# A change to a kernel

A Trainium2 kernel in raw Bass. Each change is traced through the code before it is run; then its result is given, and at the end why.

## The inputs

From the reference program:

~~~python
D_MODEL = 1024
BATCH = 1
SEQ = 256
DEPTH = 2
HEAD_DIM = 64
D_MIX = D_MODEL
A_WIDTH = D_MIX // 4
A_GROUPS = A_WIDTH // HEAD_DIM
CHUNK = 128
B_WIDTH = D_MIX // 2
B_HEADS = B_WIDTH // HEAD_DIM
DILATED_PATTERNS = ((128, 1), (512, 4), (2048, 16))
C_WIDTH = D_MIX - A_WIDTH - B_WIDTH
C_HEADS = C_WIDTH // HEAD_DIM
RET_CHUNK = 128
ROPE_BASE = 10000.0
IN_COLS = 2 * A_WIDTH + 3 * B_WIDTH + 4 * C_WIDTH
N_GROUPS = 4
EXPERTS_PER_GROUP = 4
N_EXPERTS = N_GROUPS * EXPERTS_PER_GROUP
TOP_K_INNER = 2
EXPERT_HIDDEN = D_MODEL // 2
EPS = 1e-6
kernel_name = 'hybrid_gmlp_dilated_retention_hmoe'
_drawn_inputs = setup_inputs
def setup_inputs(seed: int = 0) -> dict:
    key = jax.random.key(seed)
    ks = jax.random.split(key, 20)
    L, D = DEPTH, D_MODEL
    def nrm(k, shape, scale):
        return scale * jax.random.normal(k, shape, jnp.float32)
    return {
        'x': nrm(ks[0], (BATCH, SEQ, D), 1.0),
        'norm1': 1.0 + nrm(ks[1], (L, D), 0.05),
        'w_in': nrm(ks[2], (L, D, IN_COLS), D ** -0.5),
        'a_ln_g': 1.0 + nrm(ks[3], (L, A_WIDTH), 0.05),
        'a_ln_b': nrm(ks[4], (L, A_WIDTH), 0.02),
        'a_ws': nrm(ks[5], (L, A_GROUPS, CHUNK, CHUNK), CHUNK ** -0.5),
        'a_bs': 1.0 + nrm(ks[6], (L, A_GROUPS, CHUNK), 0.1),
        'ret_gn': 1.0 + nrm(ks[7], (L, C_WIDTH), 0.05),
        'w_out': nrm(ks[8], (L, D_MIX, D), D_MIX ** -0.5),
        'norm2': 1.0 + nrm(ks[9], (L, D), 0.05),
        'router_g': nrm(ks[10], (L, D, N_GROUPS), D ** -0.5),
        'router_gb': nrm(ks[11], (L, N_GROUPS), 0.01),
        'router_e': nrm(ks[12], (L, D, N_EXPERTS), D ** -0.5),
        'router_eb': nrm(ks[13], (L, N_EXPERTS), 0.01),
        'w_gate': nrm(ks[14], (L, N_EXPERTS, D, EXPERT_HIDDEN), D ** -0.5),
        'w_up': nrm(ks[15], (L, N_EXPERTS, D, EXPERT_HIDDEN), D ** -0.5),
        'w_down': nrm(ks[16], (L, N_EXPERTS, EXPERT_HIDDEN, D), EXPERT_HIDDEN ** -0.5),
        'final_norm': 1.0 + nrm(ks[17], (D,), 0.05),
    }
def setup_inputs(seed=0):
    import zlib
    import numpy as np
    out = dict(_drawn_inputs(seed))
    spreads = {}
    factors = {'a_ln_b': 4.402, 'router_gb': 2.902}
    for name, (base, spread) in spreads.items():
        noise = np.random.default_rng([zlib.crc32(name.encode()), seed]).standard_normal(out[name].shape)
        drawn = base * np.exp(spread * noise) if base else spread * noise
        out[name] = jnp.asarray(drawn.astype(out[name].dtype))
    for name, factor in factors.items():
        out[name] = (out[name] * factor).astype(out[name].dtype)
    return out
~~~

## The kernel

This version passes the check below. Parts that the changes do not touch are left out, as marked.

~~~python
import numpy as np
import concourse.bass as bass
from concourse import mybir
from contextlib import ExitStack
F32 = mybir.dt.float32
F32R = mybir.dt.float32r
I32 = mybir.dt.int32
U32 = mybir.dt.uint32
ALU = mybir.AluOpType
ACT = mybir.ActivationFunctionType
AX = mybir.AxisListType
P = 128
D = 1024
SEQ = 256
DEPTH = 2
T = SEQ // P
DC = D // P
HD = 64
COLS = 512
HID = D // 2
HC = HID // P
A_W, B_W, C_W = D // 4, D // 2, D // 4
GROUPS, PER_GROUP = 4, 4
EXPERTS = GROUPS * PER_GROUP
PAIRS = EXPERTS // 2
SLOTS = P // 2
GROUP = 4
GROUP_SLOTS = GROUP * P
HALF_SLOTS = GROUP_SLOTS // 2
GATHER_IN = {0: (0, 1), GROUP - 1: (1, 0), GROUP + 1: (1, 1)}
# ... lines 31 to 37 stand in the diff
GELU_CUBE = 0.044715
CONST_PARTS = [("ident", P), ("ones", P), ("logc", 3 * P), ("decay", 4 * 2 * P), ("cos", SEQ), ("sin", SEQ),
               ("before", P), ("slot", SLOTS), ("index", EXPERTS), ("causal", P)]
CONST_AT, _n = {}, 0
for _name, _w in CONST_PARTS:
    CONST_AT[_name] = (_n, _n + _w)
    _n += _w
CONST_COLS = _n
CONST_FIRST = 2 * P
def constant_table():
    c = np.zeros((P, CONST_COLS), np.float32)
    def put(name, v):
        a, b = CONST_AT[name]
        c[:, a:b] = v.reshape(P, b - a)
    i = np.arange(P)
    put("ident", np.eye(P))
    def logc(t, s):
        d = t[:, None] - s[None, :]
        n = ((d >= 0) & (d <= 128)) * 1.0 + ((d >= 0) & (d % 4 == 0)) + ((d >= 0) & (d % 16 == 0))
        return np.where(n > 0, np.log(np.maximum(n, 1)), NEG)
    put("logc", np.concatenate([logc(i, i), logc(i + P, np.arange(SEQ))], 1))
    g = 1.0 - 2.0 ** (-5.0 - np.arange(4))
    dist = np.concatenate([i[None, :] - i[:, None], P + i[None, :] - i[:, None]], 1)
    put("decay", np.where(dist[:, None, :] >= 0, g[None, :, None] ** np.maximum(dist, 0)[:, None, :], 0) * HD ** -0.5)
# ... lines 62 to 72 left out
class Signal:
    def __init__(self, sem, turn, start=0):
        self.sem, self.turn, self.start = sem, turn, start
    def at(self, i, k):
        return i * self.turn + (k + self.start)
    def item(self, g0, i, k):
        return g0 * self.turn + (i * self.turn + k + self.start)
    def group(self, g0, q, k):
        return (g0 >> 2) * self.turn + (q * self.turn + k + self.start)
def hybrid_trunk(nc, x_in, norm1, w_in, a_ln_g, a_ln_b, a_ws, a_bs, ret_gn, w_out, norm2, router_g, router_gb,
                 router_e, router_eb, w_gate, w_up, w_down, final_norm, table, out):
    ctx = ExitStack()
    with ctx:
# ... lines 86 to 99 left out
        piece_hi = [over("piece_hi0", [P, DC, COLS], gate_a_at + 4 * 2 * DC * SEQ)]
# ... lines 101 to 104 left out
        lo_homes = [over(f"piece_lo{s}", [P, DC, COLS], at) for s, at in
                    enumerate((up_at, up_at + 4 * DC * COLS, down_at, down_at + 4 * DC * COLS))]
# ... lines 107 to 115 left out
        piece_hi.append(over("piece_hi1", [P, DC, COLS], nc.sbuf_base - 4 * DC * GROUP_SLOTS))
# ... lines 117 to 121 left out
        at = 0
# ... lines 123 to 191 left out
        psum = ctx.enter_context(nc.psum_tensor("psum", [P, 8, 512], F32))
# ... lines 193 to 204 left out
        squared, summed = signal("squared", 1 + 2 * T), signal("summed", 1)
# ... lines 206 to 245 left out
        scattered, x_added = signal("scattered", 4), signal("x_added", 4, 3)
# ... lines 247 to 259 left out
        PIECE_AFTER = {ZA: BQ + 1, CQK: BK + 1, CVG: ZA + 1, BV: CVG + 1}
        PIECE_COL = {BQ: 2 * A_W, BK: 2 * A_W + B_W, CQK: 2 * A_W + 3 * B_W, ZA: 0, BV: 2 * A_W + 2 * B_W,
                     CVG: 2 * A_W + 3 * B_W + 2 * C_W}
        SPLIT = {BK: 0, ZA: 1, CQK: 2, CVG: 3, BV: 4, 6: 5, 7: 6}
        HI_BUFFER = {BK: 1, ZA: 0, CQK: 1, CVG: 0, BV: 1, 6: 0, 7: 1}
        HI_AFTER = {CQK: BK + 1, CVG: ZA + 1, BV: CQK + 1, 6: CVG + 1, 7: BV + 1}
        def gather_out(q, b, c):
            if (q, b) == (0, 0):
                return psum[:, 4 + c // 2, c % 2 * HALF_SLOTS:(c % 2 + 1) * HALF_SLOTS]
            return psum[:, GATHER_BANKS[q, b][c % 4], 0:HALF_SLOTS]
        def gathered_count(b, c):
            return b * DC + c + 1
        def half_slots(b):
            return slice(b * HALF_SLOTS, (b + 1) * HALF_SLOTS)
        def tokens_ready(eng, g0, q, b, c):
            if (q, b) == (0, 0):
                eng.wait_ge(xT_ready.sem, xT_ready.group(g0, q, c + 1))
            elif c % 2 == 0:
                eng.wait_ge(xT_ready.sem, xT_ready.group(g0, q, b * DC + c + 2))
            elif q == 0:
                eng.wait_ge(xT_ready_d.sem, xT_ready_d.group(g0, q, c + 1))
            else:
                eng.wait_ge(xT_ready_d.sem, xT_ready_d.group(g0, q, b * DC // 2 + c // 2 + 1))
        def piece_arrived(eng, l, j):
# ... lines 284 to 290 stand in the diff
        def _(sp):
            x_tiles = x_in.rearrange("b (t p) d -> p (b t) d", p=P)
            for t in range(T):
                sp.dma_start(x[:, t], x_tiles[:, t]).then_inc(x_loaded[t].sem, 16)
            for l in range(DEPTH):
                first = 0 if l == 0 else sp.value_load(items[0:1, 1:2], min_val=0, max_val=4 * PAIRS * DEPTH)
                def load_piece(j, src):
                    if l == 0 and j < 4:
                        pass
                    elif j < 2:
                        sp.wait_ge(upped.sem, upped.at(first, 0))
                    elif j < 4:
                        sp.wait_ge(downed.sem, downed.at(first, 0))
                    else:
                        sp.wait_ge(projected.sem, projected.at(l, j - 3))
                    settle(sp)
                    if j == BQ:
                        for b in range(2):
                            half = slice(None), slice(4 * b, 4 * b + 4), slice(None)
                            sp.dma_start(piece[j][half], src[half]).then_inc(bq_loaded[b].sem, 16)
                        return
                    sp.dma_start(piece[j], src).then_inc(piece_loaded[j].sem, 16)
                def load_halves(dst, src, loaded, used, g, q, back=0, quarter=None):
                    quarters = dst.shape[2] // 4
# ... lines 315 to 330 left out
                for j in range(6):
                    load_piece(j, w_in_p[bass.ds(l, 1), :, :, PIECE_COL[j]:PIECE_COL[j] + COLS]
# ... lines 333 to 335 left out
                for n in range(2):
# ... lines 337 to 342 left out
                    load_piece(6 + n, w_out_p[bass.ds(l, 1), :, :, n * COLS:(n + 1) * COLS]
# ... lines 344 to 347 left out
                load_experts(up_w, up_d, up_loaded, upped, first, l * PAIRS, 1)
                sp.wait_ge(attended.sem, attended.at(l, 2))
                settle(sp)
                load_experts(gate_w[0], gate_d, gate_loaded[0], None, None, l * PAIRS)
                load_experts(gate_w[1], gate_d, gate_loaded[1], None, None, l * PAIRS + 1, experts=(0,))
                for n in range(2):
                    sp.wait_ge(out_done.sem, out_done.at(l, T + n + 1))
                    settle(sp)
                    load_experts(down_w, down_d, down_loaded, None, None, l * PAIRS, experts=(n,))
                    if n == 0:
                        load_experts(gate_w[1], gate_d, gate_loaded[1], None, None, l * PAIRS + 1, experts=(1,))
                sp.wait_ge(items_ready.sem, items_ready.at(l, 1))
                settle(sp)
                last = sp.value_load(items[0:1, 1:2], min_val=PAIRS, max_val=4 * PAIRS * DEPTH)
                def pair(g):
                    return sp.snap((g & (PAIRS - 1)) + l * PAIRS)
# ... lines 364 to 369 left out
                load_gate(first + 2, 0)
                load_up(first + 1)
                load_down(first + 1)
                load_gate(first + 3, 1)
                load_up(first + 2)
                load_down(first + 2)
                load_up(first + 3, quarter=up_last)
                load_down(first + 3, quarter=down_last)
                with sp.Fori(first + 4, last, 4) as g0:
# ... lines 379 to 386 left out
            for n in range(2):
                for t in range(T):
                    sp.wait_ge(out_ready[t].sem, n + 1)
                    sp.dma_start(out_t[:, t, n * COLS:(n + 1) * COLS], h[:, t, n * COLS:(n + 1) * COLS]).then_inc(out_stored[t].sem, 16)
# ... lines 391 to 393 left out
        def _(pool):
# ... lines 395 to 407 left out
            for l in range(DEPTH):
# ... lines 409 to 419 left out
                if l == DEPTH - 1:
# ... lines 421 to 423 left out
            pool.wait_ge(decayed.sem, decayed.at(DEPTH - 1, 1))
            pool.dma_start(C("decay"), final_norm.rearrange("(a n) -> a n", a=1).to_broadcast([P, D])).then_inc(final_loaded.sem, 16)
        @block.scalar
        def _(act):
            act.dma_start(const[:, 0:CONST_FIRST], table[:, 0:CONST_FIRST]).then_inc(ident_loaded.sem, 16)
            def square(t, dst):
                act.activation(dst[:], x[:, t, :], ACT.Square, accum_out=sumsq[:, t:t + 1]).then_inc(squared.sem, 1)
            act.wait_ge(last_zeroed.sem, 1)
            act.activation(tables[:], last_f[:], ACT.Tanh)
            for l in range(DEPTH):
                first = 0 if l == 0 else act.value_load(items[0:1, 1:2], min_val=0, max_val=4 * PAIRS * DEPTH)
# ... lines 435 to 459 left out
                        ins = act.activation(scores[:, j, P:3 * P], scores[:, j, P:3 * P], ACT.Exp,
                                             bias=nmax[:, k, 4 + j:5 + j], scale=-1.0, accum_out=denom[:, k, 4 + j:5 + j])
                    if j == 3:
                        ins.then_inc(exped.sem, 1)
                def copy_probs(k):
                    act.wait_ge(probs_turned.sem, probs_turned.at(l, k + 1))
                    for b in (range(3) if k == 0 else (0, 2)):
                        ins = act.activation(probsT[:, k, b].rearrange("p j t -> p (j t)"), psum[:, 4 + b, :], ACT.Copy)
                    ins.then_inc(probs_copied_a.sem, 1)
                last_half = slice(None), slice(DC // 2, DC)
                act.wait_ge(gain1_loaded.sem, gain1_loaded.at(l, 16))
                for b in range(2):
                    act.wait_ge(turned.sem, turned.at(l, b + 1))
                    for c in range(4 * b, 4 * b + 4):
                        ins = act.activation(hT_first[:, c, 0:P], psum[:, 4 + b, (c % 4) * P:(c % 4 + 1) * P], ACT.Copy, scale=gain1[:, c:c + 1])
                    ins.then_inc(turn_copied_a.sem, 1)
                act.wait_ge(turn_copied_d.sem, turn_copied_d.at(l, 2))
                act.wait_ge(turn_copied_a.sem, turn_copied_a.at(l, 2))
                first_half = slice(None), slice(0, DC // 2)
                act.activation(hT_parts[0][last_half], hT_first[last_half], ACT.Copy).then_inc(hT_hi_ready.sem, 1)
                act.wait_ge(bq_loaded[1].sem, bq_loaded[1].at(l, 16))
                act.activation(piece_hi[0][last_half], piece[BQ][last_half], ACT.Copy).then_inc(bq_hi_ready.sem, 1)
                act.activation(hT_parts[0][first_half], hT_first[first_half], ACT.Copy).then_inc(hT_hi_ready.sem, 1)
                split_hi(BK)
# ... lines 484 to 490 stand in the diff
                split_hi(ZA)
                act.wait_ge(rstd_in_ready.sem, rstd_in_ready.at(l, 1))
                copy_tokens_of(BK, 0)
                split_hi(CQK)
                copy_piece(ZA, za[:, 0, :], rstd_in[:, 0:1])
                act.wait_ge(proj_copied_d.sem, proj_copied_d.at(l, ZA + 1))
                act.wait_ge(proj_copied_a.sem, proj_copied_a.at(l, ZA))
                act.activation(work0[:], za.rearrange("p t n -> p (t n)"), ACT.Square).then_inc(gelu_squared.sem, 1)
                exps(0)
                act.wait_ge(gelu_arg.sem, gelu_arg.at(l, 1))
                act.activation(work1[:], work0[:], ACT.Tanh, scale=GELU_CUBE * float(np.sqrt(2.0 / np.pi))).then_inc(gelu_tanh.sem, 1)
                split_hi(CVG)
                copy_tokens_of(CQK, 1)
                copy_probs(0)
                act.wait_ge(tokens_turned.sem, tokens_turned.at(l, 2))
                act.activation(qkc.rearrange("p c t -> p (c t)"), psum[:, PIECE_BANK[CQK]:PIECE_BANK[CQK] + 2, :].rearrange("p b n -> p (b n)"),
                               ACT.Copy).then_inc(proj_copied_a.sem, 1)
                split_hi(BV)
                def mixed_hi(dst, bank):
                    act.activation(dst, psum[:, bank, :].rearrange("p (c t) -> p c t", c=2), ACT.Copy).then_inc(hT_hi_ready.sem, 1)
                def mixed_hi_tiles(chunks, bank):
                    act.activation(mix[0][:, :, chunks, :], psum[:, bank, :].rearrange("p (c t q) -> p t c q", c=2, t=T),
                                   ACT.Copy).then_inc(hT_hi_ready.sem, 1)
# ... lines 514 to 532 left out
                def round_mixed(t, n):
                    half = slice(n * COLS, (n + 1) * COLS)
                    act.activation(x_hi[:, t, :, n * SLOTS:(n + 1) * SLOTS], x[:, t, half].rearrange("p (q c) -> p c q", c=DC),
                                   ACT.Copy).then_inc(x_hi_ready.sem, 1)
                for t in range(T):
                    for n in range(2):
                        half = slice(n * COLS, (n + 1) * COLS)
                        act.wait_ge(x_mixed.sem, x_mixed.at(l, 2 * t + n + 1))
                        act.activation(work1[:, half], x[:, t, half], ACT.Square, accum_out=half_sums[:, t, n:n + 1]).then_inc(squared.sem, 1)
# ... lines 542 to 548 left out
                last = act.alloc_register(f"act_last{l}")
                def copy_pick(g0, i):
                    act.wait_ge(pick_turned.sem, pick_turned.item(g0, i, 1))
                    act.activation(slot_scales[:, i % 2, :], psum[:, 5, 0:2], ACT.Copy)
                    act.activation(pickT[:, i % 2].rearrange("p t n -> p (t n)"), psum[:, 4, 0:SEQ], ACT.Copy).then_inc(pickT_ready.sem, 1)
                def copy_tokens(g0, q, b, chunks=range(DC)):
                    first = (q, b) == (0, 0)
                    for c in chunks if first else chunks[::2]:
                        act.wait_ge(gathered.sem, gathered.group(g0, q, gathered_count(b, c | 1 if first else c)))
                        act.activation(xT[:, c, half_slots(b)], gather_out(q, b, c), ACT.Copy,
                                       scale=gain2[:, c:c + 1]).then_inc(xT_ready.sem, 1 if first else 2)
                def item(g0, i):
                    act.wait_ge(pickT_ready.sem, pickT_ready.item(g0, i, 1))
                    act.wait_ge(gated.sem, gated.item(g0, i, 2))
                    act.activation(sig, psum[:, 0, :], ACT.Tanh, scale=slot_scales[:, i % 2, 0:1]).then_inc(gate_tanh.sem, 1)
                    if i == 0:
                        copy_tokens(g0, *GATHER_IN[i], range(0, DC // 2))
                    act.wait_ge(he_turned.sem, he_turned.item(g0, i, 1))
                    act.activation(heT.rearrange("p c n -> p (c n)"), psum[:, 0, :], ACT.Copy).then_inc(heT_ready.sem, 1)
                    if i in GATHER_IN:
                        copy_tokens(g0, *GATHER_IN[i], range(DC // 2 if i == 0 else 0, DC))
                    if i < PAIRS - 1:
                        copy_pick(g0, i + 1)
                    for n, summed_up in ((0, y_summed.item(g0, i, 1)), (1, downed.item(g0, i, 2))):
                        act.wait_ge((y_summed, downed)[n].sem, summed_up)
                        act.activation(y_hi[:, n * COLS:(n + 1) * COLS], psum[:, 2 + n, :], ACT.Copy).then_inc(y_hi_ready.sem, 1)
                act.reg_mov(last, 4 * PAIRS * DEPTH)
                with act.Fori(first, last, PAIRS) as g0:
                    copy_tokens(g0, 0, 0)
                    copy_pick(g0, 0)
                    for i in range(PAIRS):
                        item(g0, i)
                        if i == 0:
# ... lines 582 to 591 stand in the diff
            act.wait_ge(last_rstd.sem, 1)
            for n in range(2):
                half = slice(n * COLS, (n + 1) * COLS)
                act.activation(h[:, 0, half], work1[:, half], ACT.Copy, scale=rstd[:, 0:1]).then_inc(out_ready[0].sem, 1)
        @block.tensor
        def _(pe):
            for used in (gated, upped, downed, pick_turned):
                for _ in range(used.start):
                    pe.nop().then_inc(used.sem, 1)
            ident = C("ident")
            pe.wait_ge(ident_loaded.sem, 16)
            pe.wait_ge(range_zeroed.sem, 1)
            for l in range(DEPTH):
                prev = 0 if l == 0 else pe.value_load(items[0:1, 1:2], min_val=0, max_val=4 * PAIRS * DEPTH)
                def turn(src, t, bank):
                    for b in range(2):
                        for c in range(4 * b, 4 * b + 4):
                            ins = pe.transpose(psum[:, bank + b, (c % 4) * P:(c % 4 + 1) * P], src[:, t, c::DC], ident)
                        ins.then_inc(turned.sem, 1)
                def three_products(j, o, t, wait=False, between=None, chunks=range(DC)):
                    w = piece_hi[HI_BUFFER[j]], piece_lo[j]
                    parts = ((0, 0), (1, 0), (0, 1))
                    for c in chunks:
                        if between is not None and c == DC // 2:
# ... lines 616 to 699 left out
                                cols = slice((2 * j + k) * HD, (2 * j + k + 1) * HD)
                                o = psum[k * HD:(k + 1) * HD, 4 + j // 2, (j % 2) * SEQ:(j % 2 + 1) * SEQ]
                                if tile == 0:
                                    pe.matmul(o.rearrange("p (b t) -> p b t", b=2), vb[:, 0, cols], probsT[:, b, 0:2, 2 * k + j % 2, :],
                                              start=True, stop=False)
                                else:
                                    ins = pe.matmul(o[:, P:SEQ], vb[:, 1, cols], probsT[:, b, 2, 2 * k + j % 2, :], start=False, stop=True)
                    ins.then_inc(attended.sem, 1)
                def turn_mix(first, bank):
                    for c in range(2):
                        for t in range(T):
                            k = 2 * c + t
                            ins = pe.transpose(psum[:, bank, k * P:(k + 1) * P], h[:, t, (first + c) * P:(first + c + 1) * P], ident)
                    ins.then_inc(turned.sem, 1)
                def retain():
                    pe.wait_ge(decayed.sem, decayed.at(l, 1))
                    for j in range(4):
                        v = slice(j * HD, (j + 1) * HD)
                        pe.matmul(psum[:, 2, j * HD:(j + 1) * HD], decay_first[:, j, 0:P], vgc[:, 0, v], start=True, stop=True)
                        o = psum[:, 2, (4 + j) * HD:(5 + j) * HD]
                        pe.matmul(o, decay_first[:, j, P:SEQ], vgc[:, 0, v], start=True, stop=False)
                        ins = pe.matmul(o, decay_last[:, j, :], vgc[:, 1, v], start=False, stop=True)
                    ins.then_inc(retained.sem, 1)
                for t in range(T):
# ... lines 724 to 730 stand in the diff
                for g in range(4):
                    ins = pe.transpose(psum[:, 7, g * P:(g + 1) * P], ws[:, g, :], ident)
                ins.then_inc(ws_turned.sem, 1)
                project(BK)
                pe.wait_ge(ws_masked.sem, ws_masked.at(l, 1))
                project(ZA, lambda: turn_tokens(0, 6))
                score(0)
                project(CQK)
                turn_probs(0)
                turn_tokens(1, PIECE_BANK[CQK])
                def spatial():
                    pe.wait_ge(vn_ready.sem, vn_ready.at(l, 1))
                    for g in range(4):
                        ins = pe.matmul(psum[:, 7, :].rearrange("p (t n) -> p t n", t=T)[:, :, g * HD:(g + 1) * HD], wsT[:, g, :],
                                        za[:, :, A_W + g * HD:A_W + (g + 1) * HD], start=True, stop=True)
                    ins.then_inc(spatial_done.sem, 1)
                project(CVG, spatial, lambda: score(1))
                pe.wait_ge(rotated.sem, rotated.at(l, 1))
                pe.wait_ge(masked.sem, masked.at(l, 16))
                for c in range(2):
                    for tile in range(2):
                        for j in range(2):
                            rows = slice(HD * j, HD * (j + 1))
                            q, kk = rot[rows, c, :], rot[rows, 2 + c, :]
# ... lines 755 to 795 left out
                pe.matmul(psum[:, 0, 32:32 + EXPERTS], C("before"), asg[:, 0, :], start=True, stop=True).then_inc(first_ranked.sem, 1)
                turn_mixed(1)
                last = pe.alloc_register(f"pe_last{l}")
                def rank_rest(g0):
                    pe.wait_ge(assigned.sem, assigned.at(l, T))
                    pe.matmul(psum[:, 0, 48:48 + EXPERTS], C("before"), asg[:, 1, :], start=True, stop=False)
                    pe.matmul(psum[:, 0, 48:48 + EXPERTS], C("ones"), asg[:, 0, :], start=False, stop=True).then_inc(ranked.sem, PAIRS // 2)
                def count_tokens(g0):
                    pe.matmul(psum[:, 2, 0:EXPERTS], C("ones"), asg[:, 0, :], start=True, stop=False)
                    pe.matmul(psum[:, 2, 0:EXPERTS], C("ones"), asg[:, 1, :], start=False, stop=True).then_inc(ranked.sem, PAIRS // 2)
                def gather_first(g0):
                    experts = slice(0, GROUP)
                    pe.wait_ge(x_added.sem, x_added.item(g0, 0, 0))
# ... lines 809 to 811 left out
                    route(1).then_inc(second_routed.sem, PAIRS)
# ... lines 813 to 822 left out
                    for _ in range(WARM):
# ... lines 824 to 833 left out
                def gather(g0, i, chunks=range(DC)):
                    q, b = GATHER_IN[i]
                    experts = slice(b * GROUP, (b + 1) * GROUP)
                    for c in chunks:
                        if c == 0:
                            pe.wait_ge(pickT_ready.sem, pickT_ready.item(g0, i, 1))
                        if c == 3 and i > 0:
                            pe.wait_ge(heT_ready.sem, heT_ready.item(g0, i, 1))
# ... lines 842 to 860 left out
                def scatter_last(g0, i):
                    for n in range(2):
                        for part, ready in ((y_hi, y_hi_ready), (y_lo, y_lo_ready)):
                            pe.wait_ge(ready.sem, ready.item(g0, i, n + 1))
                            for t in range(T):
                                if part is y_hi:
                                    pe.wait_ge(x_added.sem, x_added.item(g0, i, t - 1))
                                ins = pe.matmul(psum[:, added_bank(i, n, t), :], pickT[:, i % 2, t, :], part[:, n * COLS:(n + 1) * COLS],
                                                start=(part is y_hi), stop=(part is y_lo))
                                if part is y_lo:
                                    ins.then_inc(scattered.sem, 1)
                def scatter(g0, i, halves=(0, 1)):
                    for n in halves:
                        pe.wait_ge(y_hi_ready.sem, y_hi_ready.item(g0, i, n + 1))
                        pe.wait_ge(y_lo_ready.sem, y_lo_ready.item(g0, i, n + 1))
                        for t in range(T):
                            pe.wait_ge(x_added.sem, x_added.item(g0, i, 2 * n + t - 1))
                            for part in (y_hi, y_lo):
                                ins = pe.matmul(psum[:, added_bank(i, n, t), :], pickT[:, i % 2, t, :], part[:, n * COLS:(n + 1) * COLS],
                                                start=(part is y_hi), stop=(part is y_lo))
                            ins.then_inc(scattered.sem, 1)
                def item(g0, i):
# ... lines 883 to 909 left out
                    pe.wait_ge(he_ready.sem, he_ready.item(g0, i, 1))
# ... lines 911 to 915 left out
                    pe.wait_ge(pickT_ready.sem, pickT_ready.item(g0, i, 1))
# ... lines 917 to 920 left out
                    if i < PAIRS - 1:
                        turn_pick(g0, i + 1)
                    pe.wait_ge(heT_ready.sem, heT_ready.item(g0, i, 1))
                    def down_part(n, chunks):
                        for c in chunks:
                            for e in range(2):
                                ins = pe.matmul(psum[e * SLOTS:(e + 1) * SLOTS, 2 + n, :], heT[:, c, e * SLOTS:(e + 1) * SLOTS],
                                                down_w[:, e, c, n * COLS:(n + 1) * COLS], start=(c == 0), stop=(c == HC - 1))
# ... lines 929 to 932 left out
                    pe.wait_ge(y_lo_ready.sem, y_lo_ready.item(g0, i, -1))
                    down_part(0, (0, 1))
                    pe.wait_ge(y_lo_ready.sem, y_lo_ready.item(g0, i, 0))
# ... lines 936 to 946 left out
                pe.reg_mov(last, 4 * PAIRS * DEPTH)
                with pe.Fori(prev, last, PAIRS) as g0:
                    gather_first(g0)
                    for i in range(PAIRS):
                        item(g0, i)
                        if i == 0:
                            pe.wait_ge(items_ready.sem, items_ready.at(l, 1))
                            pe.reg_load(last, items[0:1, 1:2])
                    scatter_last(g0, PAIRS - 1)
        @block.vector
        def _(dve):
            V = nc.vector
            def inverse_roots(m, link, first=0):
                part = slice(None), slice(first, m)
                link(V.tensor_scalar(guess_bits[part], meansq[part].bitcast(I32), -0.5, ROOT_MAGIC, ALU.mult, ALU.add))
                y0 = guess_bits[part].bitcast(F32)
                for n in range(3):
                    link(V.scalar_tensor_tensor(newton[part], y0, -0.5, meansq[part], ALU.mult, ALU.mult))
                    link(V.tensor_tensor(newton[part], newton[part], y0, ALU.mult))
                    ins = V.scalar_tensor_tensor(rstd[part], newton[part], 1.5, y0, ALU.add, ALU.mult)
# ... lines 967 to 975 left out
            for k in range(x_added.start):
                V.memset(more[:, k:k + 1], 0.0).then_inc(x_added.sem, 1)
            for k in range(y_lo_ready.start):
                V.memset(rstd_sq[:, k:k + 1], 0.0).then_inc(y_lo_ready.sem, 1)
            def square():
                V.tensor_tensor_reduce(out=h[:, 1, :], in0=x[:, 1, :], in1=x[:, 1, :], scale=1.0, scalar=0.0,
                                       op0=ALU.mult, op1=ALU.add, accum_out=sumsq[:, 1:2]).then_inc(summed.sem, 1)
# ... lines 983 to 987 left out
            for l in range(DEPTH):
# ... lines 989 to 1005 left out
                def mask(k):
# ... lines 1007 to 1009 left out
                    for j in range(4):
                        cols = slice((j % 2) * P, (j % 2 + 1) * P)
                        V.tensor_tensor_reduce(out=scores[:, j, 0:P], in0=psum[:, 6 + j // 2, cols], in1=logq[:, 0:P], scale=q_scale[:, 0:1],
                                               scalar=-3 * NEG, op0=ALU.add, op1=ALU.min, accum_out=nmax[:, k, j:j + 1]).then_inc(masked.sem, 1)
                        cols = slice((j % 2) * SEQ, (j % 2 + 1) * SEQ)
                        V.tensor_tensor_reduce(out=scores[:, j, P:3 * P], in0=psum[:, 4 + j // 2, cols], in1=logq[:, P:3 * P], scale=q_scale[:, 1:2],
                                               scalar=-3 * NEG, op0=ALU.add, op1=ALU.min, accum_out=nmax[:, k, 4 + j:5 + j]).then_inc(masked.sem, 1)
# ... lines 1017 to 1034 left out
                def pick_part(q, t, half):
                    first = GROUP * half
                    experts = slice(2 * GROUP * q + first, 2 * GROUP * q + first + GROUP)
                    V.tensor_tensor(pick[:, t, first:first + GROUP], C("slot").unsqueeze(1).to_broadcast([P, GROUP, SLOTS]),
                                    r["rank"][:, t, experts].unsqueeze(2).to_broadcast([P, GROUP, SLOTS]), ALU.is_equal).then_inc(picked.sem, 1)
                def pick_group(g0, q):
                    dve.wait_ge(pick_turned.sem, pick_turned.item(g0, GROUP * q, 0))
# ... lines 1042 to 1044 left out
                def split_x(t, n):
                    part = slice(None), t, slice(None), slice(n * SLOTS, (n + 1) * SLOTS)
                    dve.wait_ge(x_hi_ready.sem, x_hi_ready.at(l, 2 * t + n + 1))
                    V.tensor_tensor(x_lo[part], x[:, t, n * COLS:(n + 1) * COLS].rearrange("p (q c) -> p c q", c=DC), x_hi[part].bitcast(F32),
                                    ALU.subtract).then_inc(x_lo_ready.sem, 1)
                def cut_ranks(g0, q):
                    rk = r["rank"][:, :, 2 * GROUP * q:2 * GROUP * (q + 1)]
                    dve.wait_ge(picked.sem, picked.group(g0, q + l, 2 * T))
                    V.tensor_scalar(rk, rk, -float(SLOTS), None, ALU.add).then_inc(ranks_cut.sem, 1)
# ... lines 1054 to 1069 left out
                dve.wait_ge(squared.sem, squared.at(l, 1))
                dve.wait_ge(summed.sem, summed.at(l, 1))
                link(V.tensor_scalar(meansq[:, 0:T], sumsq[:], 1.0 / D, EPS, ALU.mult, ALU.add))
# ... lines 1073 to 1094 left out
                V.scalar_tensor_tensor(work0[:], work0[:], 1.0 / GELU_CUBE, zf, ALU.add, ALU.mult).then_inc(gelu_arg.sem, 1)
                norm_probs(0)
                dve.wait_ge(gelu_tanh.sem, gelu_tanh.at(l, 1))
                V.scalar_tensor_tensor(zf, work1[:], 1.0, zf, ALU.add, ALU.mult).then_inc(gelu_done.sem, 1)
# ... lines 1099 to 1106 left out
                link(V.tensor_scalar(meansq[:, 0:T], moments[:, :, 1], 4 * EPS, None, ALU.add))
# ... lines 1108 to 1112 left out
                for t in range(T):
                    v = za[:, t, A_W:2 * A_W]
                    ins = V.scalar_tensor_tensor(v, v, rstd[:, t:t + 1], ln_b[:], ALU.mult, ALU.add)
# ... lines 1116 to 1121 left out
                for t in range(T):
                    link(V.tensor_tensor(w0[:, t], psum[:, 7, t * A_W:(t + 1) * A_W].rearrange("p (g d) -> p g d", g=4),
                                         bs[:].unsqueeze(2).to_broadcast([P, 4, HD]), ALU.add))
# ... lines 1125 to 1132 left out
                V.tensor_tensor(rot[:], rot[:], partner, ALU.add).then_inc(rotated.sem, 1)
# ... lines 1134 to 1150 left out
                link(V.scalar_tensor_tensor(sgate[:], work2.rearrange("p (t n) -> p t n", t=T), 1.0, vgc[:, :, C_W:2 * C_W], ALU.add, ALU.mult))
# ... lines 1152 to 1156 left out
                link(V.tensor_reduce(gsum[:], o, AX.X, ALU.add))
                link(V.scalar_tensor_tensor(cen, gsum[:].unsqueeze(2).to_broadcast([P, 8, HD]), -1.0 / HD, o, ALU.mult, ALU.add))
                link(V.tensor_tensor(sq, cen, cen, ALU.mult))
                link(V.tensor_reduce(gsum[:], sq, AX.X, ALU.add))
                link(V.tensor_scalar(meansq[:], gsum[:], 1.0 / HD, EPS, ALU.mult, ALU.add))
# ... lines 1162 to 1171 left out
                def add_mixed(t, n):
                    dve.wait_ge(out_done.sem, out_done.at(l, 2 * t + n + 1))
                    xs = x[:, t, n * COLS:(n + 1) * COLS]
                    V.tensor_tensor(xs, psum[:, OUT_BANK[n][t], :], xs, ALU.add).then_inc(x_mixed.sem, 1)
                def first_mean(t):
                    dve.wait_ge(squared.sem, squared.at(l, 2 + 2 * t))
                    link(V.tensor_scalar(mean_half[:, t:t + 1], half_sums[:, t, 0:1], 1.0 / D, EPS, ALU.mult, ALU.add))
                def tile_root(t):
                    dve.wait_ge(squared.sem, squared.at(l, 3 + 2 * t))
                    link(V.scalar_tensor_tensor(meansq[:, t:t + 1], half_sums[:, t, 1:2], 1.0 / D, mean_half[:, t:t + 1], ALU.mult, ALU.add))
                    link(inverse_roots(t + 1, link, t))
                def choose(t):
                    if t == 0:
                        dve.wait_ge(routed.sem, routed.at(l, 1))
                    else:
                        dve.wait_ge(second_routed.sem, second_routed.item(prev, 0, PAIRS))
# ... lines 1188 to 1190 left out
                    link(V.scalar_tensor_tensor(logits, psum[:, t, 0:ROUTE], rstd[:, t:t + 1], rb[:], ALU.mult, ALU.add))
# ... lines 1192 to 1194 left out
                    link(V.scalar_tensor_tensor(R["sel"].rearrange("p (g e) -> p g e", g=GROUPS),
                                                R["gout"].unsqueeze(2).to_broadcast([P, GROUPS, PER_GROUP]), NEG,
                                                experts.rearrange("p (g e) -> p g e", g=GROUPS), ALU.mult, ALU.add))
# ... lines 1198 to 1201 left out
                    V.tensor_tensor(R["assign"], R["oh"][:, 0:EXPERTS], R["oh"][:, EXPERTS:2 * EXPERTS], ALU.add).then_inc(assigned.sem, 1)
# ... lines 1203 to 1207 left out
                def tile_rank(t):
                    link(V.scalar_tensor_tensor(r["rank"][:, t, :], psum[:, 0, 32 + EXPERTS * t:32 + EXPERTS * (t + 1)], 1.0, r["assign"][:, t, :],
                                                ALU.add, ALU.mult))
                prev = 0 if l == 0 else dve.value_load(items[0:1, 1:2], min_val=0, max_val=4 * PAIRS * DEPTH)
# ... lines 1212 to 1223 left out
                dve.wait_ge(pick_turned.sem, pick_turned.item(prev, 0, 0))
# ... lines 1225 to 1228 left out
                dve.wait_ge(ranked.sem, ranked.item(prev, 0, PAIRS // 2))
# ... lines 1230 to 1234 left out
                def combine_weights():
                    dve.wait_ge(route_exps.sem, route_exps.at(l, 1))
                    V.tensor_scalar(R["e1"], R["e"], 1.0, None, ALU.add)
                    link(V.tensor_reduce(R["gsum"], R["gexp"], AX.X, ALU.add))
                    V.reciprocal(R["gw"], R["gsum"])
                    link(V.reciprocal(R["w1"], R["e1"]))
                    link(V.tensor_tensor(R["w1"], R["w1"], R["gw"], ALU.mult))
                    V.tensor_tensor(R["cw"], R["oh"][:, :, 0:EXPERTS], r["w1"][:].to_broadcast([P, T, EXPERTS]), ALU.mult)
                    link(V.tensor_tensor(R["w2"], R["w1"], R["e"], ALU.mult))
                    V.tensor_scalar(token_scales[:, :, :, 0], rstd[:, 0:T].unsqueeze(2).to_broadcast([P, T, EXPERTS]), 0.5, None, ALU.mult)
                    link(V.scalar_tensor_tensor(rstd_sq[:], rstd[:, 0:T], 0.5, rstd[:, 0:T], ALU.mult, ALU.mult))
                    link(V.tensor_tensor(R["t1"], R["oh"][:, :, EXPERTS:2 * EXPERTS], r["w2"][:].to_broadcast([P, T, EXPERTS]), ALU.mult))
                    link(V.tensor_tensor(R["cw"], R["cw"], R["t1"], ALU.add))
                    V.tensor_tensor(token_scales[:, :, :, 1], R["cw"], rstd_sq[:].unsqueeze(2).to_broadcast([P, T, EXPERTS]),
                                    ALU.mult).then_inc(scales_ready.sem, 1)
                def count_items():
                    dve.wait_ge(ranked.sem, ranked.item(prev, 0, PAIRS))
                    link(V.tensor_reduce(fullest[:], psum[:, 2, 0:EXPERTS], AX.X, ALU.max))
                    V.tensor_copy(items[:, 0:1], last_f[:])
                    for k in range(3):
                        ins = V.tensor_scalar(more[:, k:k + 1], fullest[:], SLOTS * (k + 1) + 0.5, float(PAIRS), ALU.is_gt, ALU.mult)
                    link(ins)
                    link(V.tensor_reduce(more_sum[:], more[:], AX.X, ALU.add))
# ... lines 1258 to 1269 stand in the diff
                    dve.wait_ge(gate_open.sem, gate_open.item(g0, i, 1))
                    dve.wait_ge(upped.sem, upped.item(g0, i, 2))
                    V.scalar_tensor_tensor(he, sig, slot_scales[:, i % 2, 1:2], psum[:, 1, :], ALU.mult, ALU.mult).then_inc(he_ready.sem, 1)
                    if i > 0:
                        add_items(g0, i - 1)
                    if i == GROUP - 2:
                        pick_group(g0, 1)
                        cut_ranks(g0, 1)
                    if i == PAIRS - 1:
                        pick_group(g0 + PAIRS, 0)
                        cut_ranks(g0 + PAIRS, 0)
                    if i in GATHER_IN:
                        q, b = GATHER_IN[i]
                        for c in range(1, DC, 2):
                            dve.wait_ge(gathered.sem, gathered.group(g0, q, gathered_count(b, c)))
                            V.tensor_scalar(xT[:, c, half_slots(b)], gather_out(q, b, c), gain2[:, c:c + 1], None,
                                            ALU.mult).then_inc(xT_ready_d.sem, 2 if q == 0 else 1)
                    for n in range(2):
                        dve.wait_ge(y_hi_ready.sem, y_hi_ready.item(g0, i, n + 1))
                        ys = slice(n * COLS, (n + 1) * COLS)
                        V.tensor_tensor(y_lo[:, ys], psum[:, 2 + n, :], y_hi[:, ys].bitcast(F32), ALU.subtract).then_inc(y_lo_ready.sem, 1)
                R = {k: t[:] for k, t in r.items()}
                count_items()
                cut_ranks(prev, 0)
                combine_weights()
                assert step[0] == VSTEPS, ("VSTEPS", step[0])
                dve.wait_ge(items_ready.sem, items_ready.at(l, 1))
                settle(dve)
                last = dve.value_load(items[0:1, 1:2], min_val=PAIRS, max_val=4 * PAIRS * DEPTH)
                with dve.Fori(prev, last, PAIRS) as g0:
                    for i in range(PAIRS):
                        item(g0, i)
                    add_items(g0, PAIRS - 1)
                dve.wait_ge(x_added.sem, x_added.at(last, 0))
            step = [0]
            def link(ins):
                step[0] += 1
                ins.then_inc(v_last.sem, 1)
# ... lines 1308 to 1314 stand in the diff
            inverse_roots(T, link).then_inc(last_rstd.sem, 1)
            dve.wait_ge(last_rstd.sem, 1)
            for n in range(2):
                half = slice(n * COLS, (n + 1) * COLS)
                V.scalar_tensor_tensor(h[:, 1, half], x[:, 1, half], rstd[:, 1:2], C("decay")[:, half],
                                       ALU.mult, ALU.mult).then_inc(out_ready[1].sem, 1)
NAMES = ["x", "norm1", "w_in", "a_ln_g", "a_ln_b", "a_ws", "a_bs", "ret_gn", "w_out", "norm2", "router_g", "router_gb",
         "router_e", "router_eb", "w_gate", "w_up", "w_down", "final_norm"]
def kernel(**inputs):
    import concourse.bacc as bacc
    from concourse.bass_utils import run_bass_kernel_spmd as run
    nc = bacc.Bacc("TRN2", target_bir_lowering=False, num_devices=1)
    arrays, args = {}, []
    for name in NAMES:
        a = np.ascontiguousarray(inputs[name])
        arrays[f"in_{name}"] = a
        args.append(nc.dram_tensor(f"in_{name}", a.shape, mybir.dt.from_np(a.dtype), kind="ExternalInput").ap())
    arrays["table"] = constant_table()
    args.append(nc.dram_tensor("table", (P, CONST_COLS), F32, kind="ExternalInput").ap())
    args.append(nc.dram_tensor("out", (1, SEQ, D), F32, kind="ExternalOutput").ap())
    hybrid_trunk(nc, *args)
    return run(nc, [arrays], core_ids=[0]).results[0]["out"]
~~~

## The check

Each version is built for the chip and then run in the instruction-level simulator with its race detector on. The run must end, and the outputs must be finite and agree with the reference within bounds. A version can fail by a data race, a semaphore race, a deadlock, NaN or inf, wrong values, a read of memory that it has not written, or a refusal by the build. The simulator fills memory that was never written with NaN and refuses most reads of bytes that still belong to an earlier tile.

## Change 1, to the kernel above

~~~diff
--- before.py
+++ after.py
@@ -31,7 +31,7 @@
 GATHER_BANKS = {(0, 1): (4, 5, 6, 7), (1, 0): (4, 5, 1, 0), (1, 1): (4, 5, 1, 0)}
 ROUTE = GROUPS + EXPERTS
 PADS = 8 - GROUPS
-WARM = 3
+WARM = 2
 EPS = 1e-6
 NEG = -1e30
 ROOT_MAGIC = float(0x5f3759df)
@@ -284,7 +284,7 @@
             eng.wait_ge(piece_loaded[j].sem, piece_loaded[j].at(l, 16))
         OUT_BANK = ((3, 7), (0, 1))
         def added_bank(i, n, t):
-            return 4 + 2 * n + t if i == PAIRS - 1 else 6 + t
+            return 4 + 2 * t + n if i == PAIRS - 1 else 6 + t
         MIXED_BANK = (4, 2)
         block = ctx.enter_context(nc.Block())
         @block.sync
@@ -484,7 +484,7 @@
                 if l == 0:
                     act.wait_ge(x_loaded[0].sem, 16)
                 else:
-                    act.wait_ge(x_added.sem, x_added.at(first, -1))
+                    act.wait_ge(x_added.sem, x_added.at(first, -2))
                 square(0, work0)
                 act.wait_ge(projected.sem, projected.at(l, BQ + 1))
                 act.activation(qkb[:, 0:2, :], psum[:, 0:2, 0:SEQ], ACT.Copy).then_inc(proj_copied_a.sem, 1)
@@ -582,10 +582,10 @@
                             act.wait_ge(items_ready.sem, items_ready.at(l, 1))
                             act.reg_load(last, items[0:1, 1:2])
             last = act.value_load(items[0:1, 1:2], min_val=PAIRS, max_val=4 * PAIRS * DEPTH)
-            for n in range(2):
-                for t in range(T):
+            for t in range(T):
+                for n in range(2):
                     half = slice(n * COLS, (n + 1) * COLS)
-                    act.wait_ge(x_added.sem, x_added.at(last, 2 * n + t - 3))
+                    act.wait_ge(x_added.sem, x_added.at(last, 2 * t + n - 3))
                     act.activation(work0[:, half] if t == 0 else h[:, 1, half], x[:, t, half], ACT.Square,
                                    accum_out=half_sums[:, t, n:n + 1]).then_inc(squared.sem, 1)
             act.wait_ge(gained.sem, 1)
@@ -724,7 +724,7 @@
                     if l == 0:
                         pe.wait_ge(x_loaded[t].sem, 16)
                     else:
-                        pe.wait_ge(x_added.sem, x_added.at(prev, t - 1))
+                        pe.wait_ge(x_added.sem, x_added.at(prev, 2 * t - 2))
                     turn(x, t, 4 + 2 * t)
                 project(BQ)
                 pe.wait_ge(ws_loaded.sem, ws_loaded.at(l, 16))
@@ -1258,12 +1258,11 @@
                     link(V.scalar_tensor_tensor(last_f[:], last_f[:], float(PAIRS), more_sum[:], ALU.add, ALU.add))
                     V.tensor_copy(items[:, 1:2], last_f[:]).then_inc(items_ready.sem, 1)
                 def add_items(g0, i):
-                    for n in range(2):
-                        for t in range(T):
-                            k = 2 * n + t
-                            dve.wait_ge(scattered.sem, scattered.item(g0, i, k + 1))
-                            xs = x[:, t, n * COLS:(n + 1) * COLS]
-                            V.tensor_tensor(xs, psum[:, added_bank(i, n, t), :], xs, ALU.add).then_inc(x_added.sem, 1)
+                    for n, t in ((0, 0), (1, 0), (0, 1), (1, 1)) if i == PAIRS - 1 else ((0, 0), (0, 1), (1, 0), (1, 1)):
+                        k = 2 * n + t
+                        dve.wait_ge(scattered.sem, scattered.item(g0, i, k + 1))
+                        xs = x[:, t, n * COLS:(n + 1) * COLS]
+                        V.tensor_tensor(xs, psum[:, added_bank(i, n, t), :], xs, ALU.add).then_inc(x_added.sem, 1)
                 def item(g0, i):
                     dve.wait_ge(gate_tanh.sem, gate_tanh.item(g0, i, 1))
                     V.scalar_tensor_tensor(sig, sig, 1.0, psum[:, 0, :], ALU.add, ALU.mult).then_inc(gate_open.sem, 1)
@@ -1308,7 +1307,7 @@
                 dve.wait_ge(v_last.sem, step[0])
             dve.wait_ge(final_loaded.sem, 16)
             V.tensor_tensor(work1[:], x[:, 0, :], C("decay"), ALU.mult).then_inc(gained.sem, 1)
-            dve.wait_ge(squared.sem, squared.at(DEPTH, T))
+            dve.wait_ge(squared.sem, squared.at(DEPTH, 2 * T - 1))
             link(V.tensor_scalar(mean_half[:], half_sums[:, :, 0], 1.0 / D, EPS, ALU.mult, ALU.add))
             dve.wait_ge(squared.sem, squared.at(DEPTH, 2 * T))
             link(V.scalar_tensor_tensor(meansq[:, 0:T], half_sums[:, :, 1], 1.0 / D, mean_half[:], ALU.mult, ALU.add))
~~~

### Trace

1. The diff in order.
 - `WARM` goes from 3 to 2 and sets the trip count of a loop in `gather_first`.
 - `added_bank` for the last pair becomes `4 + 2 * t + n`, PSUM banks 4 to 7.
 - ACT's wait before `square(0, work0)` goes from `x_added.at(first, -1)` to `-2`.
 - ACT's final squares become t-major, with wait offset `2 * t + n - 3`.
 - PE's wait before `turn(x, t, 4 + 2 * t)` goes from `t - 1` to `2 * t - 2`.
 - `add_items` for pair 7 visits (n,t) = (0,0), (1,0), (0,1), (1,1).
 - The DVE wait for the first half sums goes from `T` to `2 * T - 1`.

2. WARM. The printed use is `for _ in range(WARM):`, whose body is left out. A count of 2 is a legal trip count. Whether an increment in the body is tallied elsewhere cannot be read; the printed increments in that area (`second_routed` by PAIRS) do not depend on it. Nothing printed fails.

3. Banks of pair 7. Old: (0,0)=4, (0,1)=5, (1,0)=6, (1,1)=7. New: (0,0)=4, (1,0)=5, (0,1)=6, (1,1)=7. Both maps are one-to-one, and both PE and DVE call `added_bank`. PE writes hi t0, hi t1, lo t0, lo t1 within each n. For n=0 two groups are open, in banks 4 and 6; for n=1, in 5 and 7. The Trainium skill (PSUM) says a first matmul clears written-bits over its whole bank on the quadrants written; separate banks keep the groups intact.

4. Is bank 6 free when (0,1) now takes it earlier than before? Pair 6 uses 6 + t, so its (1,0) sits in bank 6 and its (1,1) in bank 7. `x_added` has turn 4 and start 3. With g0=0, i=7, PE waits for 28+t-1+3: 30 at t=0, 31 at t=1. Value 31 is 3 + 28, every add of pairs 0 to 6. The t=1 wait precedes the first write to bank 6, so pair 6's reads of 6 and 7 have finished. At t=0 the count is 30, so DVE may still be reading bank 7 while PE writes bank 4: different banks. This is closed for g0=8 too, as both sides gain 32.

5. Banks 4 and 5 also hold the turned pick for pair 7. ACT copies bank 5 to `slot_scales`, then bank 4 to `pickT`, the latter incrementing `pickT_ready`. PE waits for `pickT_ready.item(g0, i, 1)` in `item` before scattering, and ScalarE is strict FIFO. `turn_pick(g0, i + 1)` runs only for i < 7, so nothing refills these banks for an eighth pair. Bank 5 is now written even later than before.

6. DVE waits in the new order. `scattered` increments arrive on PE as (0,0), (0,1), (1,0), (1,1), that is 1, 2, 3, 4 within the pair. DVE waits for k+1: (0,0) 1, (1,0) 3, (0,1) 2, (1,1) 4. At 3 bank 5 is complete; the wait for 2 is already met and bank 6 was complete at 2. While DVE reads bank 4 PE may write 6, then 5 and 7. While DVE reads 5 or 6 PE may write only 7. At 4 PE is finished. No same-bank overlap appears.

7. Could waiting for 3 before 2 stop PE? For n=1 PE needs `y_hi_ready` and `y_lo_ready` at 2, and DVE issues both y_lo subtractions in `item` before `add_items(g0, PAIRS - 1)`. PE's n=1 waits on `x_added` are again 30 and 31, which need no add of pair 7. There is no cycle.

8. Same-engine read after write on x. Pair 7's (0,0) add reads what pair 6's (0,0) wrote. PE's lo t0 matmul follows hi t1, which waited for 31, so `scattered` 1 already implies all pair 6 adds. Pair 7's four adds touch disjoint parts of x. For the next group, `gather_first` waits for `x_added.item(g0, 0, 0)`, 4·g0+3, all adds of the previous group, so the order inside pair 7 is invisible and banks 4 to 7 are free for gathering. Pairs 1 to 6 retain the old order and their `2 * n + t - 1` waits retain their meaning.

9. Layer 1, PE. With prev=8: t=0 waits for 32-2+3 = 33. Total before pair 7 is 3+28 = 31, so 33 is two adds: (0,0) and (1,0). That is all of x[:, 0], from banks 4 and 5. `turn(x, 0, 4)` reads x[:, 0] and writes exactly banks 4 and 5. DVE may be reading 6 or 7. t=1 waits for 32+0+3 = 35, all four adds; it reads x[:, 1] and writes 6 and 7. Without the new bank map this early wait would have met bank 5 in use; the map removes that.

10. Layer 1, ACT. `at(first, -2)` is also 33, so `square(0, work0)` reads a completed x[:, 0]. Could work0 share bytes with y_hi or y_lo, still read by PE's last matmul? The homes are left out. The old 34 had the third add behind `scattered` 3, and the new 33 has its second add behind `scattered` 3. The PE progress guaranteed is identical; only one DVE add on x and PSUM is released earlier. No new exposure arises.

11. Final squares, last=16: base before the final pair is 63. The waits are 64, 65, 66, 67 for (t,n) = (0,0), (0,1), (1,0), (1,1). Adds in order give x[0] n0, x[0] n1, x[1] n0, x[1] n1. Each wait matches its operand. The work0 second half is written after two adds, again behind `scattered` 3 as before. The h[:, 1] first half moves from two adds to three, and its square now comes behind those of t=0.

12. Sums. `squared` turn is 1+4 = 5. `at(DEPTH, 3)` = 13 means squares (0,0), (0,1), (1,0) are done, so `half_sums[:, :, 0]` is complete for both tiles. The old value 12 would miss (1,0), but the diff raises it. `2 * T` = 14 covers column 1. ACT is the sole printed incrementer here, and DVE's later write of h[:, 1] follows 14. The x reads for `gained` sit after DVE's `x_added.at(last, 0)`, which still means everything.

13. Weighing. Every printed partial count of `x_added` that reaches pair 7's adds was moved with the order, except the first wait of `scatter` for pair 0, which follows the wait of `gather_first` for all adds of the previous group. The riskiest new access is PE's transpose of tile 0 into banks 4 and 5 after only two adds; `4 + 2 * t + n` together with the count of 33 closes it. A partial wait in unprinted lines remains the only doubt. The forecast is that the run ends with correct values.

Verdict before the run: it passes the check (chance of passing: 93 in 100).

### Result

The version passed the check.

## Why change 1 passed

A near version failed with a data race:

~~~text
PsumBankConflict: PSUM bank conflict (core 0): PE WRITE(psum) and the earlier DVE READ(psum) both use PSUM bank 5, partitions 0-31, and nothing orders them: the earlier instruction is DVE instruction #310 and engine PE is only synchronized with DVE instructions through #309.
Prior Instruction I-5870 : DVE TensorTensor wait:S[scattered]>=R[DVE_tmp_5867] out=[dt.float32@x_set+1024:[[2048, 128], [1, 512]]] in=[dt.float32@psum_set+2560:[[4096, 128], [1, 512]], dt.float32@x_set+1024:[[2048, 128], [1, 512]]] op=AluOpType.add  update:S[x_added]++1
[cut]
~~~

From that version to this one:

~~~diff
--- before.py
+++ after.py
@@ -285,5 +285,5 @@
         OUT_BANK = ((3, 7), (0, 1))
         def added_bank(i, n, t):
-            return 4 + 2 * n + t if i == PAIRS - 1 else 6 + t
+            return 4 + 2 * t + n if i == PAIRS - 1 else 6 + t
         MIXED_BANK = (4, 2)
         block = ctx.enter_context(nc.Block())
~~~

The change makes layer 1 turn tile 0 early. PE now waits for `x_added.at(prev, 2 * t - 2)`. With prev = 8 and t = 0 that is 33: three start increments, 28 adds of pairs 0 to 6 and two adds of pair 7. In the new DVE order those two are (n,t) = (0,0) and (1,0), which complete `x[:, 0]`. `turn(x, t, 4 + 2 * t)` then writes banks 4 and 5 while DVE may still add tile 1. `return 4 + 2 * t + n if i == PAIRS - 1 else 6 + t` puts tile 0 in banks 4 and 5 and tile 1 in 6 and 7, so the released banks are exactly those the turn overwrites.

The near version kept `4 + 2 * n + t`. Its third add, (0,1), read bank 5. The message shows that read: `psum_set+2560` is 5 × 512, and `x_set+1024` is tile 1, first half. PE is synchronized through DVE #309, the second add, while the read is #310. The printed part does not name the PE write; it is likely the tile 0 turn. The deciding wait and banks come from the code. The rule against unordered access by two engines to one bank and quadrant comes from the message and the Trainium skill's PSUM page.

On a chip. No chip run of this version is shown, and a pass in the simulator leaves that open.

The trace in hindsight. The forecast was right. Step 9 decided it: 33 means two adds, and "Without the new bank map this early wait would have met bank 5 in use" names the near version's failure.

Step 6 is false at the layer boundary: "While DVE reads 5 or 6 PE may write only 7". During the bank 6 read the count is already 33, so the layer 1 turn may write banks 4 and 5 too. It is harmless, and step 9 has it right.

The counts 30 and 31, 33 and 35, 64 to 67, and 13 and 14 recount correctly. Step 2 rested on the unprinted body of the `WARM` loop, and step 10 on the unprinted home of `work0`. The pass settles both doubts, and that about unprinted partial waits, for the checker only.

To carry over. When a change reorders adds out of PSUM and lowers a partial wait on their counter, list which banks the lower count frees and compare them with the banks the waiting engine writes next. Check the data it reads separately, because complete data does not mean free banks.
